# A change to a kernel

A Trainium2 kernel in raw Bass. Each change is traced through the code before it is run; then its result is given, and at the end why.

## The inputs

From the reference program:

~~~python
D_MODEL = 1024
BATCH = 1
SEQ = 512
DEPTH = 2
D_BRANCH = 512
M_HEADS = 4
M_HEAD_DIM = D_BRANCH // M_HEADS
M_CHUNK = 64
M_CONV = 4
R_BLOCKS = 8
R_BLOCK_DIM = D_BRANCH // R_BLOCKS
R_CONV = 4
R_C = 8.0
A_HEADS = 8
A_HEAD_DIM = D_BRANCH // A_HEADS
IDX_HEADS = 8
IDX_DIM = 64
TOPK_MAX = 256
Q_BLOCK = 128
ROPE_THETA = 10000.0
D_FF = 3 * D_MODEL
FFN_CONV = 3
EPS = 1e-6
IN_SPLITS = (
    2 * D_BRANCH,
    D_BRANCH,
    D_BRANCH,
    M_HEADS,
    M_HEADS,
    D_BRANCH,
    D_BRANCH,
    D_BRANCH,
    D_BRANCH,
    D_BRANCH,
    IDX_HEADS * IDX_DIM,
    IDX_DIM,
    IDX_HEADS,
    3 * D_MODEL,
)
N_IN = sum(IN_SPLITS)
CHUNK = 64
D_RWKV = D_MODEL // 2
HEAD_SIZE = 64
N_HEADS = D_RWKV // HEAD_SIZE
D_DECAY_LORA = max(32, int(round(1.8 * D_MODEL ** 0.5 / 32)) * 32)
D_AAA_LORA = max(32, int(round(1.8 * D_MODEL ** 0.5 / 32)) * 32)
D_MV_LORA = max(32, int(round(0.7 * D_MODEL ** 0.5 / 32)) * 32)
D_POOL = D_MODEL // 2
N_MOD = 6 * D_MODEL
def setup_inputs(seed=0):
    out = dict(first_inputs(seed))
    for name, value in second_inputs(seed + 1).items():
        if name != "x":
            out[name + "_2"] = value
    return out
def setup_inputs(seed=0):
    import zlib
    import numpy as np
    out = dict(_drawn_inputs(seed))
    spreads = {}
    factors = {'mlstm_conv_b': 5.5,
     'mlstm_i_bias': 64.0,
     'mlstm_norm': 5.305,
     'rglru_b_a': 44.713,
     'rglru_b_x': 23.775,
     'ffn_conv_b': 3.239,
     'norm_final': 2.729,
     'v_down_2': 2.987,
     'mu_v_2': 7.021,
     'w_up_2': 8.0,
     'a0_2': 8.0,
     'v0_2': 64.0,
     'v_up_2': 2.956,
     'k_k_2': 15.22,
     'k_a_2': 4.192,
     'lnx_g_2': 10.987,
     'lnx_b_2': 60.595,
     'pool_scale_2': 9.388,
     'norm_ffn': 4.118,
     'norm2_g_2': 3.491}
    for name, (base, spread) in spreads.items():
        noise = np.random.default_rng([zlib.crc32(name.encode()), seed]).standard_normal(out[name].shape)
        drawn = base * np.exp(spread * noise) if base else spread * noise
        out[name] = __import__('jax').numpy.asarray(drawn.astype(out[name].dtype))
    for name, factor in factors.items():
        out[name] = (out[name] * factor).astype(out[name].dtype)
    return out
~~~

## The kernel

This version passes the check below. Parts that the changes do not touch are left out, as marked.

~~~python
import math
from collections import namedtuple
from contextlib import ExitStack, contextmanager
import numpy as np
import concourse.bass as bass
from concourse import mybir
FP32 = mybir.dt.float32
FP32R = mybir.dt.float32r
ALU = mybir.AluOpType
ACT = mybir.ActivationFunctionType
AX = mybir.AxisListType
P = 128
D = 1024
S = 512
DEPTH = 2
KD = D // P
# ... lines 17 to 19 left out
SLOT = 256
# ... lines 21 to 31 left out
CH = 64
# ... lines 33 to 38 left out
def constants():
# ... lines 40 to 43 left out
    cols = {}
    cols["ident"] = (p == c)
    cols["ones"] = np.ones((P, P))
# ... lines 47 to 92 left out
        last = [n for n in nums if n + 1 not in nums]
# ... lines 94 to 108 left out
        self.core = core
# ... lines 110 to 177 left out
        after = self.sections[at + len(names):at + len(names) + 1] if more else []
# ... lines 179 to 193 left out
class Kernel:
    SQ, NTMP, RSTD, ROWS = 17, 12, 14, 27
# ... lines 196 to 204 left out
        self.core = core = Core(nc, ctx)
# ... lines 206 to 210 left out
        self.cols = core.sb("param_cols", [P, 2, P])
# ... lines 212 to 218 left out
        self.ps = ctx.enter_context(nc.psum_tensor("banks", [P, 8, S], FP32))
# ... lines 220 to 226 left out
    def c(self, name):
        a, b = CONST_COLS[name]
        return self.const[:, a:b]
# ... lines 230 to 238 left out
    def params(self, bank=5):
        nc, core, ps = self.nc, self.core, self.ps
# ... lines 241 to 270 left out
    def pe_feature(self, pe, u, spent=None, between=None, done=0, order=range(KD), ready=None):
        ring, hi, lo = self.ring, self.hi, self.lo
        for s in (0, 1):
# ... lines 274 to 276 left out
            for t in (0, 1):
# ... lines 278 to 282 left out
                for at, k in enumerate(order):
                    cols = slice(t * P, t * P + P)
# ... lines 285 to 303 left out
    def pe_token(self, pe, u):
        ring, hi, lo = self.ring, self.hi, self.lo
        for s in (0, 1):
# ... lines 307 to 309 left out
            for tt in range(ST):
                if s == 0:
                    pe.wait_ge(ring.bank_free[tt], u)
                rows = slice(tt * P, tt * P + P)
# ... lines 314 to 326 left out
    def sq(self, i):
        return self.arena[:, self.SQ + i % 4, :]
    def square_act(self, act, n, i, m, pairs=True):
# ... lines 330 to 336 left out
        self.nc.scalar.activation(self.sq(slot), self.x[:, m, :], ACT.Square).then_inc(n.squared, 1)
    def six_dve(self, dve, n, j):
        def add(to, other):
            self.nc.vector.tensor_tensor(self.sq(to), self.sq(to), self.sq(other), ALU.add).then_inc(n.pair, 1)
# ... lines 341 to 351 left out
    def sum_columns(self, pe, n, sq, cols, first, last):
# ... lines 353 to 355 left out
        for t in range(ST):
            ins = self.nc.tensor.matmul(self.ps[:, 4 + t, 0:w], sq[:, t * P:t * P + P], cols,
                                        start=first, stop=last)
        return ins
    def sum_slot(self, pe, n, slot, first, last):
        return self.sum_columns(pe, n, self.sq(slot), self.c("ones")[:, 0:1], first, last)
    def spread_pe(self, pe, n, rstd, bank, wait=True):
# ... lines 363 to 415 left out
    def pe_first(self, pe, u, n):
        ring, nc, hi, lo = self.ring, self.nc, self.hi, self.lo
        for s in (0, 1):
# ... lines 419 to 421 left out
            for k in range(KD):
                if s == 0:
                    pe.wait_ge(n.hi, k + 1)
                for t in (0, 1):
                    b, cols = 2 * s + t, slice(t * P, t * P + P)
# ... lines 427 to 432 left out
                for t in (0, 1):
                    b, cols = 2 * s + t, slice(t * P, t * P + P)
# ... lines 435 to 438 left out
    def pe_first_plain(self, pe, u, n, order, sums, spread):
        ring, nc, hi, lo = self.ring, self.nc, self.hi, self.lo
        for s in (0, 1):
# ... lines 442 to 444 left out
            for at, k in enumerate(order):
                if s == 0:
                    pe.wait_ge(n.hi, at + 1)
                for t in (0, 1):
                    b, cols = 2 * s + t, slice(t * P, t * P + P)
# ... lines 450 to 455 left out
                for t in (0, 1):
                    b, cols = 2 * s + t, slice(t * P, t * P + P)
# ... lines 458 to 465 left out
    def pe_first_scaled(self, pe, u, n, order, between, spent):
        ring, nc, hi, lo = self.ring, self.nc, self.hi, self.lo
        for s in (0, 1):
# ... lines 469 to 471 left out
            for at, k in enumerate(order):
                if s == 0:
                    pe.wait_ge(n.hi, at + 1)
                for t in (0, 1):
                    b, cols = 2 * s + t, slice(t * P, t * P + P)
# ... lines 477 to 482 left out
                for t in (0, 1):
                    b, cols = 2 * s + t, slice(t * P, t * P + P)
# ... lines 485 to 492 left out
    def pe_next_normalised(self, pe, u, n, order):
        ring, hi, lo = self.ring, self.hi, self.lo
        for s in (0, 1):
# ... lines 496 to 501 left out
            for at, t in steps:
                b, k, cols = 2 * s + t, order[at], slice(t * P, t * P + P)
# ... lines 504 to 511 left out
    def pe_second_plain(self, pe, u, order, spent):
        ring, hi, lo = self.ring, self.hi, self.lo
        for s in (0, 1):
# ... lines 515 to 520 left out
            for at, t in steps:
                b, k, cols = 2 * s + t, order[at], slice(t * P, t * P + P)
# ... lines 523 to 535 left out
    def merge(self, srcs, gate, acc_at, prod_at, out, first_bank=None, last_gates=None, conditions=None):
        nc, core, ring, ps, A = self.nc, self.core, self.ring, self.ps, self.arena
# ... lines 538 to 568 left out
        def pe_part(pe):
            for b in range(n_br):
# ... lines 571 to 574 left out
                for s in (0, 1):
# ... lines 576 to 578 left out
                    for t in range(4):
# ... lines 580 to 587 left out
                        cols = slice(t * P, t * P + P)
# ... lines 589 to 594 left out
        def dve_part(dve):
            def lo_of(b):
                dve.wait_ge(y_hi, b + 1 - first_made)
                hl = slice(4 * (b % 2), 4 * (b % 2) + 4)
# ... lines 599 to 634 left out
class Outer:
# ... lines 636 to 653 left out
    def at(self, i, s):
        return slice(self.base + 2 * s, self.base + 2 * s + self.width(i))
# ... lines 656 to 662 left out
    def slot_pe(self, pe, i, s, first, left=None):
# ... lines 664 to 669 left out
        for kk in range(width):
            op = self.base + 2 * s + kk
            for m in (self.first_order if first and kk == 0 else range(KD)):
                if first and kk == 0:
                    self.bank_ready(pe, m)
                cols = slice(m * P, m * P + P)
# ... lines 676 to 683 left out
    def last_pe(self, pe, between):
# ... lines 685 to 689 left out
        for n, m in enumerate(self.order):
            cols = slice(m * P, m * P + P)
# ... lines 692 to 703 left out
        last = self.pairs - 1
# ... lines 705 to 750 left out
    def add_dve(self, dve, n):
        k, m = self.k, self.order[n]
        if n == KD - 1:
            dve.wait_ge(k.ring.done[1], self.u0 + self.pairs)
        else:
            dve.wait_ge(self.tile_ok, n + 1)
        x = k.x[:, m, :]
        if n == 0 and self.x_ready is not None:
            self.x_ready(dve)
        if self.gate is None:
            i = k.nc.vector.tensor_tensor(x, x, k.ps[:, m, :], ALU.add)
        else:
            i = k.nc.vector.scalar_tensor_tensor(x, k.ps[:, m, :], self.gate(m), x, ALU.mult, ALU.add)
        i.then_inc(self.n.x, 1)
# ... lines 765 to 768 left out
    def norm(self, gain, shift=None, both=False):
# ... lines 770 to 792 left out
        def dve_part(dve):
            self.dve(dve)
            for i in range(KD):
                self.add_dve(dve, i)
# ... lines 797 to 808 left out
    def plain(self, gain, root_wide, conditions=None, places=range(KD)):
# ... lines 810 to 813 left out
        def sums(pe):
            pe.wait_ge(n.pair, 7)
            for t in range(ST):
                last = k.nc.tensor.matmul(k.ps[:, 4, t:t + 1], k.sq(0)[:, t * P:t * P + P], k.c("ones")[:, 0:1],
# ... lines 818 to 836 left out
        def dve_part(dve):
# ... lines 838 to 850 left out
            for i in range(KD):
                self.add_dve(dve, i)
# ... lines 853 to 869 left out
    def scaled(self, gain, shift, root_wide, column_sums, column_at, shift_sums):
        k, n, last_u, last = self.k, self.n, self.u0 + self.pairs, self.pairs - 1
        nc, ps = k.nc, k.ps
# ... lines 873 to 875 left out
        def sums(pe):
            pe.wait_ge(sums_ok, 2)
            for j in range(4):
                nc.tensor.matmul(ps[:, 4, 4 + j:5 + j], column_sums[:, j * P:j * P + P], k.c("ones")[:, 0:1],
                                 start=True, stop=True)
            pe.wait_ge(n.pair, 7)
            for t in range(ST):
                ins = nc.tensor.matmul(ps[:, 4, t:t + 1], k.sq(0)[:, t * P:t * P + P], k.c("ones")[:, 0:1],
# ... lines 884 to 901 left out
        def dve_part(dve):
# ... lines 903 to 911 left out
            for i in range(KD):
                self.add_dve(dve, i)
# ... lines 914 to 928 left out
    def norm_twice(self, nxt):
        k, n, last_u = self.k, self.n, self.u0 + self.pairs
        ps, nc = k.ps, k.nc
        r1, r12 = (k.token_cols(j) for j in (0, 1))
        roots = k.arena[:, k.RSTD, 0:2 * ST]
        def sums(pe, i):
            pe.wait_ge(n.squared, i + 1)
            k.sum_columns(pe, n, k.sq(i), nxt.sum_cols[:, self.order[i], :], i == 0, i == KD - 1).then_inc(n.summed, 1)
# ... lines 937 to 957 left out
        def dve_part(dve):
            self.dve(dve)
            for i in range(KD):
                self.add_dve(dve, i)
# ... lines 962 to 981 left out
class First(Kernel):
    AQ, AK, AV, QI, KI, SC, YB, T = 0, 4, 8, 12, 16, 17, 21, 25
# ... lines 984 to 1040 left out
    def token_half(self, pe, u, s, between={}):
# ... lines 1042 to 1044 left out
        for tt in range(ST):
            if s == 0:
                pe.wait_ge(ring.bank_free[tt], u)
            rows = slice(tt * P, tt * P + P)
# ... lines 1049 to 1058 left out
    def top_rounds(self, dve, qt, r0, r1):
        A, w, best = self.arena, (qt + 1) * P, self.small[:, 0:8]
        total = A[:, self.SC + qt, 0:w]
        left = A[:, self.SC, S - w:S] if qt < 3 else A[:, self.AV + 2, 0:w]
        for r in range(r0, r1):
            src = total if r == 0 else left
# ... lines 1065 to 1068 left out
        if r1 == TOP_K // 8:
            self.nc.vector.tensor_scalar(total, left, TAKEN / 2, NEG, ALU.is_ge, ALU.mult)
    def branch_inputs(self, n, rope_dram, small_dram, before, after=None, raw=None, late=None):
        nc, core, ring, ps, A = self.nc, self.core, self.ring, self.ps, self.arena
# ... lines 1073 to 1101 left out
        rows_ok, aw_t = sem("gate_rows"), sem("index_weights_t")
# ... lines 1103 to 1116 left out
        cent, sq_ok, var_ok, std_ok, y_ok, yt, yt_used = (sem("centred"), sem("squared"), sem("var"), sem("std"),
# ... lines 1118 to 1168 left out
        def spent_pe(pe):
# ... lines 1170 to 1174 left out
            for k in range(KD):
                for t in (0, 1):
                    cols = slice(t * P, t * P + P)
# ... lines 1178 to 1183 left out
        def aw_pe(pe):
            pe.wait_ge(rows_ok, 2 if late else 1)
# ... lines 1186 to 1189 left out
        def am_pe(pe):
            pe.wait_ge(am_rows, 1)
            for tt in range(ST):
                cols = slice(tt * P, tt * P + P)
# ... lines 1194 to 1197 left out
        def index_pe(pe, qt, hs):
            w = (qt + 1) * P
            for h in hs:
# ... lines 1201 to 1207 left out
                rows = slice(64 * (h % 2), 64 * (h % 2) + 64)
# ... lines 1209 to 1235 left out
        def lru_pe(pe, j):
# ... lines 1237 to 1239 left out
            for q in (0, 1):
                r = slice(64 * q, 64 * q + 64)
# ... lines 1242 to 1356 left out
        def lru_gates_act(act, j):
# ... lines 1358 to 1362 left out
            for m, name in ((0, "lru_ba"), (1, "lru_bx")):
                for q in (0, 1):
                    r = slice(64 * q, 64 * q + 64)
# ... lines 1366 to 1372 left out
        def square_act(act, h):
            act.wait_ge(cent, h + 1)
            nc.scalar.activation(A[:, self.MK + h, :], A[:, self.MQ + h, :], ACT.Square).then_inc(sq_ok, 1)
# ... lines 1376 to 1387 left out
        def act_part(act):
# ... lines 1389 to 1400 left out
            act.drain().then_inc(rows_ok, 1)
# ... lines 1402 to 1513 left out
        def forget_dve(dve):
# ... lines 1515 to 1518 left out
            else:
                dve.wait_ge(rows_ok, 1)
# ... lines 1521 to 1545 left out
        def index_sum(dve, qt, hs):
            w = (qt + 1) * P
            total = A[:, self.SC + qt, 0:w]
            for h in hs:
# ... lines 1550 to 1552 left out
                if h == 0:
                    ts_(total, relu[c % 2][:, 0:w], g, None, ALU.mult).then_inc(relu_used, 1)
                else:
                    stt_(total, relu[c % 2][:, 0:w], g, total, ALU.mult, ALU.add).then_inc(relu_used, 1)
                dve.drain()
            if hs[-1] == A_HEADS - 1:
                diag = total[:, qt * P:qt * P + P]
# ... lines 1560 to 1609 left out
        def var_dve(dve, h):
            v = stat[:, 4 * h:4 * h + 4]
            dve.wait_ge(sq_ok, h + 1)
# ... lines 1613 to 1664 left out
        def dve_part(dve):
# ... lines 1666 to 1679 left out
            if late:
# ... lines 1681 to 1687 left out
                dve.wait_ge(rows_ok, 1)
                tt_(aw_rows, aw_rows, late.root_wide[64:72, :], ALU.mult).then_inc(rows_ok, 1)
# ... lines 1690 to 1807 left out
    def gates_attention(self):
        nc, core, ring, ps, A = self.nc, self.core, self.ring, self.ps, self.arena
# ... lines 1810 to 1817 left out
        total = self.small[:, 66:98]
        SC = 64 ** -0.5
# ... lines 1820 to 1854 left out
        def score_pe(pe, n0, p):
# ... lines 1856 to 1859 left out
            for h in (2 * p, 2 * p + 1):
                r = slice(64 * (h % 2), 64 * (h % 2) + 64)
# ... lines 1862 to 1920 left out
        def att_act(act, n0):
            qt = order[n0]
            n = (qt + 1) * P
            for h in range(A_HEADS):
                c = n0 * A_HEADS + h
                act.wait_ge(negmax, c + 1)
                nc.scalar.activation(prob[c % 2][:, 0:n], prob[c % 2][:, 0:n], ACT.Exp, bias=mx[:, c % 2:c % 2 + 1],
                                     scale=SC, accum_out=total[:, c:c + 1]).then_inc(p_sum, 1)
# ... lines 1929 to 1971 left out
        def att_dve(dve, n0):
# ... lines 1973 to 1992 left out
            tot = total[:, n0 * A_HEADS:(n0 + 1) * A_HEADS]
# ... lines 1994 to 2055 left out
    def ffn_up(self, late, conditions, mod_at, params, down):
# ... lines 2057 to 2061 left out
        nc, core, ring, ps, A = self.nc, self.core, self.ring, self.ps, self.arena
# ... lines 2063 to 2098 left out
        def act_part(act):
# ... lines 2100 to 2116 left out
            def turn(i, more=True):
                if more:
                    act.wait_ge(ada_used, i + 1)
                    conditions.load(act, i)
                for t in (0, 1):
                    self.wait_tile(act, i + u, t)
                    nc.scalar.activation(pad[t][:, 3:3 + S], ps[:, t, :], ACT.Copy)\
                        .then_inc(ring.bank_free[t], 1)
                    act.drain().then_inc(pad_ok, 1)
                self.schedule.hi(act, i + (u + 1), 0)
                gelu(act, i)
            turn(2, False)
            self.schedule.hi(act, u + 3, 1)
            with act.Fori(3, LAST) as i:
                turn(i)
                self.schedule.hi(act, i + (u + 1), 1)
            turn(LAST, False)
# ... lines 2134 to 2228 left out
        down.bank_ready, down.first_order = bank_ready, (0, 1, 6, 7, 2, 3, 4, 5)
# ... lines 2230 to 2247 left out
        self.down = Outer(self, "d_", "down", 6, hidden, cut=True)
# ... lines 2249 to 2278 left out
        down = self.down
# ... lines 2280 to 2286 left out
        down = self.down
# ... lines 2288 to 2293 left out
class Second(Kernel):
# ... lines 2295 to 2298 left out
    KB_TM, V_TM, BB_TM = 40, 32, 44
# ... lines 2300 to 2370 left out
        nc, core, ring, ps, A = self.nc, self.core, self.ring, self.ps, self.arena
# ... lines 2372 to 2534 left out
    def prepare(self, v_first):
        nc, core, ring, ps, A = self.nc, self.core, self.ring, self.ps, self.arena
# ... lines 2537 to 2542 left out
        sq_ok, ss, root, rk_ok, bonus, bv_ok = (sem("key_sq"), sem("key_ss"), sem("key_root"), sem("rk"),
# ... lines 2544 to 2573 left out
        def pe_part(pe):
# ... lines 2575 to 2579 left out
            for j in range(4):
                c = slice(j * P, j * P + P)
# ... lines 2582 to 2595 left out
                pe.wait_ge(sq_ok, j + 1)
# ... lines 2597 to 2656 left out
        def dve_part(dve):
# ... lines 2658 to 2661 left out
            for j in range(4):
# ... lines 2663 to 2666 left out
                tt_(T[2], kk, kk, ALU.mult).then_inc(sq_ok, 1)
# ... lines 2668 to 2710 left out
    def halves(self, h):
        return slice(64 * h, 64 * h + 64)
# ... lines 2713 to 2722 left out
    def scan(self):
        nc, core, ps, A = self.nc, self.core, self.ps, self.arena
# ... lines 2725 to 2748 left out
        cols = lambda cc, pr: slice((cc * NP + pr) * CH, (cc * NP + pr) * CH + CH)
        quarter = lambda pr: slice(pr * CH, pr * CH + CH)
        upper = lambda pr: slice(256 + pr * CH, 256 + pr * CH + CH)
# ... lines 2752 to 2754 left out
        narrow = lambda pr: slice(pr * CH, pr * CH + CH // 2)
        narrow_upper = lambda pr: slice(256 + pr * CH, 256 + pr * CH + CH // 2)
        def pe_part(pe):
            def key_products(g, cc, pr, bank, left):
                tok = slice((2 * g + cc) * CH, (2 * g + cc) * CH + CH)
# ... lines 2760 to 2775 left out
            def output(g, cc, pr):
                tok = slice((2 * g + cc) * CH, (2 * g + cc) * CH + CH)
# ... lines 2778 to 2783 left out
            def right_side(g, cc, pr):
                tok = slice((2 * g + cc) * CH, (2 * g + cc) * CH + CH)
# ... lines 2786 to 2840 left out
            def turn(n):
                src, _, g = TURNS[n]
                pe.wait_ge(tm_used, n + 3)
                self.turn_tokens(src, g, 4 + n % 2).then_inc(tm_turned, 1)
            start_products(0)
            outer_products(0)
            turn(0)
            for g in range(-1, 3):
# ... lines 2849 to 2854 left out
                for n in range(LAST + 1):
# ... lines 2856 to 2862 left out
                    if g < 0:
                        turn((1, 3, 5, 6, 7)[n])
# ... lines 2865 to 2882 left out
                    if g < 0:
                        if n < 2:
                            turn(2 * n + 2)
# ... lines 2886 to 2977 left out
        def dve_part(dve):
# ... lines 2979 to 3024 left out
            def turn(cc):
                nc.vector.transpose(XX[cc][:, 0:256], XX[cc][:, 256:512]).then_inc(xt_ok, 1)
# ... lines 3027 to 3031 left out
            for g in range(-1, 3):
# ... lines 3033 to 3036 left out
                for n in range(LAST):
# ... lines 3038 to 3052 left out
                    for cc in (0, 1):
                        turn(cc)
# ... lines 3055 to 3069 left out
    def mixed(self):
        nc, core, ring, ps, A = self.nc, self.core, self.ring, self.ps, self.arena
        u = self.u0["gates_a"] + 1
        sem = core.sem
        cent, sq_ok, var_ok, root, y_ok, yt, y_out = (sem("centred"), sem("sq_tm"), sem("var"), sem("std"),
# ... lines 3075 to 3077 left out
        sq = self.tiles(self.V_TM, 4).rearrange("p g (u n) -> p (g u) n", n=CH)
# ... lines 3079 to 3101 left out
        def act_part(act):
            act.wait_ge(cent, 1)
            nc.scalar.activation(sq, y, ACT.Square).then_inc(sq_ok, 1)
# ... lines 3105 to 3122 left out
        def dve_part(dve):
# ... lines 3124 to 3130 left out
            dve.wait_ge(sq_ok, 1)
            nc.vector.tensor_reduce(stat, sq, AX.X, ALU.add)
# ... lines 3133 to 3152 left out
    def shift_sums(self, dve, s):
# ... lines 3154 to 3160 left out
        total = self.arena[:, 16, s * SLOT:s * SLOT + SLOT]
        last = nc.vector.tensor_scalar(total, w[:, 0, :], self.shift2(0), None, ALU.mult)
        for k in range(1, KD):
            dve.drain()
            last = nc.vector.scalar_tensor_tensor(total, w[:, k, :], self.shift2(k), total, ALU.mult, ALU.add)
        return last
    def gate_up(self, late, params, down):
        nc, core, ring, ps, A = self.nc, self.core, self.ring, self.ps, self.arena
# ... lines 3169 to 3183 left out
        def act_part(act):
            def turn(i):
                for t in (0, 1):
                    self.wait_tile(act, i + u, t)
                    act.wait_ge(used, i * 2 + (t + 1))
                    nc.scalar.activation(g[t], ps[:, t, :], ACT.Silu).then_inc(silu_ok, 1)
                self.schedule.hi(act, i + (u + 1), 0)
# ... lines 3191 to 3202 left out
            with act.Fori(1, LAST) as i:
                turn(i)
                self.schedule.hi(act, i + (u + 1), 1)
            turn(LAST)
# ... lines 3207 to 3217 left out
                dve.wait_ge(n.hi, KD + at + 1)
                stt_(self.lo[:, order[at], :], normed[at], shift(order[at]), self.hi[:, order[at], :].bitcast(FP32),
                     ALU.add, ALU.subtract).then_inc(n.lo, 1)
            def product(i, t):
                self.wait_tile(dve, i + u, 2 + t)
                dve.wait_ge(silu_ok, i * 2 + (t + 1))
                dst = A[:, bass.ds(i * 2 + (self.HID + t), 1), :].rearrange("p a n -> p (a n)")
                nc.vector.tensor_tensor(dst, ps[:, 2 + t, :], g[t], ALU.mult).then_inc(used, 1)
                dve.sem_inc(ring.bank_free[t], 1)
                dve.drain().then_inc(ring.bank_free[2 + t], 1)
            dve.wait_ge(root_ok, 1)
            normalised(0)
            normalised(1)
            for t in (0, 1):
                self.wait_tile(dve, u, t)
                tt_(g[t], ps[:, t, :], root_wide, ALU.mult).then_inc(rooted_ok, 1)
                dve.drain().then_inc(ring.bank_free[t], 1)
            self.schedule.lo(dve, u + 1, 0)
            for at in range(KD):
                lower(at)
                if at + 2 < KD:
                    normalised(at + 2)
            for t in (0, 1):
                self.wait_tile(dve, u, 2 + t)
                tt_(up[t], ps[:, 2 + t, :], root_wide, ALU.mult).then_inc(ring.bank_free[2 + t], 1)
            self.schedule.lo(dve, u + 1, 1)
            dve.drain()
            for t in (0, 1):
                dve.wait_ge(silu_ok, t + 1)
                stt_(A[:, self.HID + t, :], up[t], column(2 + t), g[t], ALU.add, ALU.mult).then_inc(used, 1)
            with dve.Fori(1, LAST) as i:
                self.schedule.lo(dve, i + (u + 1), 0)
                for t in (0, 1):
                    product(i, t)
                self.schedule.lo(dve, i + (u + 1), 1)
            self.schedule.lo(dve, u + LAST + 1, 0)
            if params:
                params.dve(dve)
            product(LAST, 0)
            for s in (0, 1):
                down.lo(dve, 0, s)
            product(LAST, 1)
            self.schedule.lo(dve, u + LAST + 1, 1)
        def bank_ready(pe, m):
            if m < 4:
                pe.wait_ge(ring.bank_free[m], u + LAST + 1)
            elif m == 5 and params:
                pe.wait_ge(params.cols_ok, 1)
        down.bank_ready = bank_ready
        return Parts(None, pe_part, act_part, dve_part)
    def output(self, down, out):
        nc, core, ps, A = self.nc, self.core, self.ps, self.arena
        sem = core.sem
        x_ok, sq_ok, sq_sum, scaled = sem("f_x"), sem("f_squared"), sem("f_sq_sum"), sem("f_scaled")
        ss_ok, r_ok, rows_ok, left_ok, right_ok, out_done = (sem("f_sum"), sem("f_rstd"), sem("f_rows"), sem("f_left"),
                                                            sem("f_right"), sem("out_done"))
        mean_ok, root_ok = sem("f_mean"), sem("f_root")
        total = A[:, self.RSTD, :]
        rstd = self.small[:, 0:ST]
        y = A[:, 0:8, :].rearrange("p (t k) n -> p t (k n)", t=ST)
        down.order = list(range(KD))
        down.n = down.n._replace(x=x_ok)
        def sp_part(sp):
            for t in range(ST):
                sp.wait_ge(left_ok, t + 1)
                sp.wait_ge(right_ok, t + 1)
                sp.dma_start(out[0, t * P:t * P + P, :], y[:, t, :]).then_inc(out_done, 16)
            sp.wait_ge(out_done, 16 * ST)
        def turn(pe, m, ts):
            for t in ts:
                last = nc.tensor.transpose(ps[:, m // 4 * 4 + t, m % 4 * P:m % 4 * P + P],
                                           self.x[:, m, t * P:t * P + P], self.c("ident"))
            return last
        def pe_part(pe):
            def between(i):
                if i == 5:
                    pe.wait_ge(scaled, 4)
                    turn(pe, 0, range(4))
                    turn(pe, 1, range(4))
                if i == 6:
# ... lines 3298 to 3311 stand in the diff
            last.then_inc(rows_ok, 1)
        def act_part(act):
            down.act(act)
            for m in range(KD):
                act.wait_ge(x_ok, m + 1)
                if m >= 2:
                    act.wait_ge(sq_sum, m - 1)
                nc.scalar.activation(self.sq(m % 2), self.x[:, m, :], ACT.Square).then_inc(sq_ok, 1)
                nc.scalar.activation(self.x[:, m, :], self.x[:, m, :], ACT.Copy, scale=self.col("gain", m))\
                    .then_inc(scaled, 1)
            act.wait_ge(mean_ok, 1)
            nc.scalar.activation(rstd, rstd, ACT.Sqrt).then_inc(root_ok, 1)
            act.wait_ge(r_ok, 1)
            for t in range(ST):
                nc.scalar.activation(y[:, t, 0:512], ps[:, t, :], ACT.Copy, scale=rstd[:, t:t + 1])\
                    .then_inc(left_ok, 1)
        def dve_part(dve):
            down.dve(dve)
            def total_of(m):
                dve.wait_ge(sq_ok, m + 1)
                if m == 0:
                    i = nc.vector.tensor_copy(total, self.sq(0))
                else:
# ... lines 3335 to 3353 stand in the diff
    def front(self, nxt, out_dram=None):
        out = Outer(self, "o_", "w_out", 2, lambda i, s: self.tiles(8 + 4 * i + 2 * s, 2),
                    gate=lambda m: self.mod[:, 16 + m:17 + m])
        mixed = self.mixed()
        merge = self.merge([self.KK, self.R], lambda b, m: self.gate_tile(8 * b + m), 8, 44, out,
                           first_bank=lambda pe, m: pe.wait_ge(self.core.sem("y_affine"), m - 3))
        out.bank_ready = merge.bank_ready
        x_in = self.core.sem("x_in")
        out.x_ready = lambda dve: dve.wait_ge(x_in, 16)
        n1, late = out.scaled(self.gain2, self.shift2, self.arena[:, 15, :], self.arena[:, 16, :], self.small[:, 4:8],
                              self.shift_sums)
        def hidden(i, s):
            if isinstance(i, int) and i == 0:
                return self.tiles(self.HID + s, 1)
            return self.arena[:, bass.ds(i * 4 + (self.HID + 2 * s - 2), 2), :]
        self.down = Outer(self, "e_" if nxt else "last_", "down_first", 6, hidden, first=1, gate=lambda m: self.mod[:, 40 + m:41 + m],
                          cut=nxt is not None)
        params = nxt.params() if nxt else None
        up = self.gate_up(late, params, self.down)
        after = self.down.early() if nxt else self.output(self.down, out_dram)
        def sp_part(sp):
            mixed.sp(sp)
            self.load(sp, ["branch", "branch_a"])
            merge.first_done(sp)
            sp.wait_ge(self.core.sem("x_kept"), 16)
            sp.dma_start(self.x[:, :, :], self.kept_x).then_inc(x_in, 16)
            sp.wait_ge(self.core.sem("branch_lo"), 1)
            sp.dma_start(self.up_copy, self.schedule.section(self.u0["gu"]).src(0, 1)[0][1])\
                .then_inc(self.core.sem("up_copy_in"), 16)
            self.load(sp, ["w_out"])
            if params:
                params.sp(sp)
            self.load(sp, ["gu", "down_first", "down"], more=False)
            if after.sp:
                after.sp(sp)
        def pe_part(pe):
            mixed.pe(pe)
            merge.pe(pe)
            n1.pe(pe)
            up.pe(pe)
            after.pe(pe)
        def act_part(act):
            mixed.act(act)
            merge.act(act)
            n1.act(act)
            up.act(act)
            after.act(act)
        def dve_part(dve):
            mixed.dve(dve)
            if params:
                params.clear(dve)
            merge.dve(dve)
            n1.dve(dve)
            up.dve(dve)
            after.dve(dve)
        return Parts(sp_part, pe_part, act_part, dve_part)
    def back_scan(self, nxt, pool_w, lora_w, v_first):
        down = self.down
        down.settle()
        norm = down.norm(nxt.gain1, nxt.shift1, both=True)
        return joined(Parts(lambda sp: nxt.load_first(sp, "lora"), *norm[1:]),
                      nxt.inputs(down.n, pool_w, lora_w, lambda sp: sp.wait_ge(down.n.lo, KD)),
                      nxt.prepare(v_first), nxt.scan())
def joined(*parts):
    def of(name):
        def part(eng):
            for p in parts:
                if p._asdict()[name] is not None:
                    p._asdict()[name](eng)
        return part
    return Parts(of("sp"), of("pe"), of("act"), of("dve"))
def emit(core, block, *parts, last=False):
    whole = joined(*parts)
    stage, passed = core.stages, core.sem("ring_passed")
    @block.sync
    def _(sp):
        if stage:
            sp.wait_ge(passed, 5 * stage)
        whole.sp(sp)
        if not last:
# ... lines 3434 to 3513 left out
        core = f[0].core
# ... lines 3515 to 3527 left out
    nc, core, ps, A = k.nc, k.core, k.ps, k.arena
# ... lines 3529 to 3531 left out
    ss_ok, mean_ok, root_ok, diag_ok, x_t = (core.sem("x_ss"), core.sem("x_mean"), core.sem("x_root"),
                                             core.sem("x_diag"), core.sem("x_t"))
# ... lines 3534 to 3707 left out
~~~

## The check

Each version is built for the chip and then run in the instruction-level simulator with its race detector on. The run must end, and the outputs must be finite and agree with the reference within bounds. A version can fail by a data race, a semaphore race, a deadlock, NaN or inf, wrong values, a read of memory that it has not written, or a refusal by the build. The simulator fills memory that was never written with NaN and refuses most reads of bytes that still belong to an earlier tile.

## Change 1, to the kernel above

~~~diff
--- before.py
+++ after.py
@@ -3298,14 +3298,19 @@
                     turn(pe, 2, range(4))
                     turn(pe, 3, range(4))
             down.pe(pe, between)
-            for m in range(4, KD):
-                pe.wait_ge(scaled, m + 1 if m > 6 else 7)
-                last = turn(pe, m, range(3))
-            pe.wait_ge(sq_sum, KD)
+            pe.wait_ge(scaled, KD - 1)
+            for m in range(4, KD - 1):
+                turn(pe, m, range(3))
+            pe.wait_ge(sq_sum, KD - 1)
+            pe.wait_ge(sq_ok, KD)
             for t in range(ST):
-                last = nc.tensor.matmul(ps[:, 7, t:t + 1], total[:, t * P:t * P + P], self.c("ones")[:, 0:1],
-                                        start=True, stop=True)
+                cols = slice(t * P, t * P + P)
+                nc.tensor.matmul(ps[:, 7, t:t + 1], total[:, cols], self.c("ones")[:, 0:1], start=True, stop=False)
+                last = nc.tensor.matmul(ps[:, 7, t:t + 1], self.sq((KD - 1) % 2)[:, cols], self.c("ones")[:, 0:1],
+                                        start=False, stop=True)
             last.then_inc(ss_ok, 1)
+            pe.wait_ge(scaled, KD)
+            turn(pe, KD - 1, range(3)).then_inc(rows_ok, 1)
             pe.wait_ge(r_ok, 1)
             for m in range(4, KD):
                 last = turn(pe, m, (3,))
@@ -3335,19 +3340,20 @@
                     dve.drain()
                     i = nc.vector.tensor_tensor(total, total, self.sq(m % 2), ALU.add)
                 i.then_inc(sq_sum, 1)
-            for m in range(KD):
+            for m in range(KD - 1):
                 down.add_dve(dve, m)
                 if m:
                     total_of(m - 1)
-            total_of(KD - 1)
+            total_of(KD - 2)
+            down.add_dve(dve, KD - 1)
             dve.wait_ge(ss_ok, 1)
             nc.vector.tensor_scalar(rstd, ps[:, 7, 0:ST], 1.0 / D, EPS, ALU.mult, ALU.add).then_inc(mean_ok, 1)
             dve.wait_ge(root_ok, 1)
             nc.vector.reciprocal(rstd, rstd)
             dve.drain().then_inc(r_ok, 1)
             for t in range(ST):
-                if t == 3:
-                    dve.wait_ge(rows_ok, 1)
+                if t in (0, 3):
+                    dve.wait_ge(rows_ok, 1 + t // 3)
                 nc.vector.tensor_scalar(y[:, t, 512:1024], ps[:, 4 + t, :], rstd[:, t:t + 1], None, ALU.mult)\
                     .then_inc(right_ok, 1)
         return Parts(sp_part, pe_part, act_part, dve_part)
~~~

### Trace

1. The diff, in order.
 - PE hunk, transposes: `pe.wait_ge(scaled, KD - 1)`, then turns of m = 4, 5, 6 for t = 0..2. It touches `scaled`, `self.x`, and banks 4, 5, 6.
 - PE hunk, sum: waits on `sq_sum` 7 and `sq_ok` 8, then two matmuls per t into `ps[:, 7, t:t + 1]`, one over `total` and one over `self.sq(1)`. `ss_ok` goes on the last.
 - PE hunk, tail: wait on `scaled` 8, turn of m = 7 for t = 0..2, and a new increment of `rows_ok`.
 - DVE hunk, sums: `add_dve(7)` moves behind `total_of(6)`; `total_of(7)` is gone.
 - DVE hunk, output: waits on `rows_ok` at t = 0 (value 1) and t = 3 (value 2).

2. The DVE order by hand. m = 0: `add_dve(0)`. m = 1: `add_dve(1)`, `total_of(0)`. m = 4: `add_dve(4)`, `total_of(3)`. m = 6: `add_dve(6)`, `total_of(5)`. Then `total_of(6)`, `add_dve(7)`, and the wait on `ss_ok`. `sq_sum` ends at 7, since `total_of` runs for 0..6. `x_ok` ends at 8, because `down.n._replace(x=x_ok)` makes `add_dve` increment it.

3. Can ACT starve? ACT at m waits `x_ok` m + 1 and, from m = 2, `sq_sum` m − 1. At m = 2 it needs 1, from `total_of(0)`, which follows `add_dve(1)`. At m = 6 it needs 5, from `total_of(4)`, which runs after `add_dve(5)`. At m = 7 it needs 6, from `total_of(5)`, and `x_ok` 8. `total_of(6)` waits `sq_ok` 7, which ACT gives at m = 6 without needing `add_dve(7)`. Then `add_dve(7)` waits `k.ring.done[1]` at `u0 + pairs`, fed by matmuls in `down.pe`, which stands earlier on PE than every changed wait. The lines of `last_pe` that raise it are left out, but the diff does not alter them.

4. Does `between` inside `down.pe` still get its values? At i = 5 it waits `scaled` 4, which needs ACT through m = 3: `x_ok` 4 and `sq_sum` 2. `total_of(1)` follows `add_dve(2)`. DVE's order through m = 6 is the same as before the diff, so nothing here depends on the moved `add_dve(7)`. The wait at i = 6 is left out; the printed turns that follow it are of tiles 2 and 3.

5. PE's changed waits, for a cycle. `scaled` 7 comes from ACT m = 6. `sq_sum` 7 comes from `total_of(6)`. `sq_ok` 8 comes from ACT's Square at m = 7, which needs `add_dve(7)`, itself free after `down.pe`. `scaled` 8 comes from ACT's Copy at m = 7, placed before `act.wait_ge(mean_ok, 1)`. `r_ok` needs `ss_ok`, `mean_ok` and `root_ok`, none of which needs `rows_ok`. PE has issued the `rows_ok` transpose before it waits `r_ok`. No cycle appears.

6. Do the early transposes overwrite a bank that DVE still reads? For m = 4..6 and t = 0..2, `turn` writes `ps[:, m // 4 * 4 + t, ...]`, hence banks 4, 5, 6, columns 0..127, 128..255 and 256..383. Those banks held the down products for tiles 4, 5, 6, read by `add_dve(4..6)`. `scaled` 7 follows `x_ok` 7, which is incremented on completion of `add_dve(6)`, so the reads are over. `add_dve(7)` may run at this moment, but it reads bank 7. The Trainium skill's page "PSUM — Partial Sum Buffer" makes a collision one of bank × quadrant, so bank 7 against banks 4..6 is clean.

7. Is bank 7 free for the sum matmuls? It carries down tile 7 until `add_dve(7)` has read it. `sq_sum` 7 alone would not show that, since `total_of(6)` now precedes `add_dve(7)`. The added `pe.wait_ge(sq_ok, KD)` does: Square at m = 7 starts after `act.wait_ge(x_ok, m + 1)` with 8, and that increment rides on `add_dve(7)`.

8. The operands. `total` is last written by `total_of(6)` with `sq_sum` to 7; no later writer exists, as `total_of(7)` is gone. `self.sq((KD - 1) % 2)` is `sq(1)`. Its last writer is Square m = 7, the eighth `sq_ok`; before it, ACT waited `sq_sum` 6, so `total_of(5)` had finished reading m = 5 from the same slot. `total` holds squares 0..6 and `sq(1)` square 7: each once. Both are slices of the arena as used before, 128 columns against a ones column of width 1, legal stationary and moving operands.

9. Does the two-matmul group accumulate properly? t = 0: start, then `start=False, stop=True` onto column 0, with no PE write between them in queue order. t = 1: start clears the bits of all of bank 7, column 0's included, but column 0 already has both parts and only bits are cleared, not data, by the same PSUM page. t = 3 ends likewise. The groups never interleave, so no partial sum is lost.

10. `ss_ok` sits on the eighth matmul. By the skill's TensorE page matmuls complete in program order, so one increment covers all eight. DVE then reads `ps[:, 7, 0:ST]` while PE may run the turn of m = 7 for t = 0..2, in banks 4, 5, 6, columns 384..511. Different banks. Bank 7 is next written by `turn(pe, m, (3,))` after `r_ok`, which follows DVE's read.

11. Does the turn of m = 7 read the scaled tile? `pe.wait_ge(scaled, KD)` is met by ACT's eighth Copy, which writes `self.x[:, 7, :]` in place. Square of that tile stands just before the Copy on ACT. PE's `sq(1)` reads do not touch x.

12. `rows_ok`: first increment on the t = 2 transpose of m = 7, second by the kept line `last.then_inc(rows_ok, 1)`. `last` is then the t = 3 transpose of m = 7, since the r_ok loop reassigns it. Both come from PE in order. DVE waits 1 at t = 0 (1 + 0) and 2 at t = 3 (1 + 1); values t = 1, 2 need no wait because value 1 covers banks 4..6 for all of m = 4..7. Could the second increment meet the first wait alone? No, it is later on the same in-order engine.

13. ACT's reads of banks 0..3 wait only `r_ok`. Their turns precede `ss_ok` on PE, and `ss_ok` leads through DVE to `r_ok`, so the chain is kept. DVE's reads of banks 4..6 overlap PE's writes to bank 7 only.

14. Same-engine hazards on DVE: `total_of(6)` directly follows `total_of(5)`, both updating `total`; `dve.drain()` stands in front of the add for every m above 0. `add_dve(7)` touches x tile 7, bank 7 and its gate column only. The `rstd` chain still crosses `mean_ok`, `root_ok` and a drain. Lines 765 to 768 after the increment in `add_dve` are left out; nothing printed ties them to the order against `total_of`.

15. Weighing: the riskiest new access is the start matmul into bank 7 against `add_dve(7)`, together with the PE read of `sq(1)`; `pe.wait_ge(sq_ok, KD)` closes both. The next is DVE's read of banks 4..6, closed by the `rows_ok` wait at t = 0. No printed line yields a race, cycle or lost sum, so the forecast is a pass, with small doubt for the unseen lines.

Verdict before the run: it passes the check (chance of passing: 92 in 100).

### Result

The version passed the check. It also gave the right result on a Trainium2 chip.

## Why change 1 passed

A near version failed with a data race:

~~~text
PsumBankConflict: PSUM bank conflict (core 0): DVE READ(banks) and the earlier PE WRITE(banks) both use PSUM bank 4, partitions 0-31, and nothing orders them: the earlier instruction is PE instruction #17772 and engine DVE is only synchronized with PE instructions through #17771.
Prior Instruction I-23829 :  PE Matmult wait:S[x_ss]>=8 out=[dt.float32@banks_set+2432:[[4096, 128], [1, 128]]] in=[dt.float32@consts_set:[[1410, 128], [1, 128]], dt.float32@x_set+3584:[[4096, 128], [1, 128]]] start_tensor_calc=True stop_tensor_calc=True is_transpose=True tile_size=(128, 128) tile_position=(0, 0) 
[cut]
~~~

From that version to this one:

~~~diff
--- before.py
+++ after.py
@@ -3311,5 +3311,5 @@
             last.then_inc(ss_ok, 1)
             pe.wait_ge(scaled, KD)
-            turn(pe, KD - 1, range(3))
+            turn(pe, KD - 1, range(3)).then_inc(rows_ok, 1)
             pe.wait_ge(r_ok, 1)
             for m in range(4, KD):
@@ -3353,6 +3353,6 @@
             dve.drain().then_inc(r_ok, 1)
             for t in range(ST):
-                if t == 3:
-                    dve.wait_ge(rows_ok, 1)
+                if t in (0, 3):
+                    dve.wait_ge(rows_ok, 1 + t // 3)
                 nc.vector.tensor_scalar(y[:, t, 512:1024], ps[:, 4 + t, :], rstd[:, t:t + 1], None, ALU.mult)\
                     .then_inc(right_ok, 1)
~~~

The easiest break was bank 4. In this version the turn of m = 7 for t = 0..2 is issued after `last.then_inc(ss_ok, 1)`, so the chain `ss_ok`, `mean_ok`, `root_ok` to DVE's reads of `ps[:, 4 + t, :]` covers PE only up to the last sum matmul. The transposes into banks 4, 5 and 6, columns 384..511, fall outside it.

`turn(pe, KD - 1, range(3)).then_inc(rows_ok, 1)` with `dve.wait_ge(rows_ok, 1 + t // 3)` at t = 0 closes that gap: the increment rides on the t = 2 transpose, and the Trainium skill's TensorE page has matmuls complete in program order, so value 1 covers all three. Value 2 at t = 3 covers the bank 7 turns.

The near version lacks exactly this increment and the t = 0 wait. Its message shows it: a DVE read and a PE transpose write both use bank 4, and DVE is synchronized only through #17771, one instruction before #17772. That neighbour is likely the last sum matmul, which carries `ss_ok`. The rule, from the PSUM page and the message, is that two engines on one bank and quadrant must be ordered. In the old code all t = 0..2 turns preceded the sum, so `ss_ok` protected them.

The trace in hindsight. Step 12 decided it, with step 10 placing the m = 7 turns after `ss_ok`. Step 4 is false where it says that the wait at i = 6 is left out: `if i == 6:` is line 3297 and `turn(pe, 2, range(4))` is line 3298, so no wait stands between them, and tiles 2 and 3 are covered by the wait on `scaled` 4 at i = 5, earlier on PE; its conclusion stands. Step 13's "DVE's reads of banks 4..6 overlap PE's writes to bank 7 only" holds because of step 12's wait. Step 15 ranks the bank 7 start matmul as riskiest and banks 4..6 next; the near run broke at the second of these. Step 3 rested on the left-out lines of `last_pe`, and step 14 left open lines 765 to 768, left out after `add_dve`; the pass in the simulator and the right result on the chip settle both doubts for this program.

To carry over. When matrix work is moved behind the instruction that carries a semaphore, check every reader of the banks it writes for a wait on a later increment of that engine.
